# A change to a kernel

A Trainium2 kernel in raw Bass. Each change is traced through the code before it is run; then its result is given, and at the end why.

## The inputs

From the reference program:

~~~python
D_MODEL = 1024
BATCH = 1
SEQ = 256
DEPTH = 2
N_MIXERS = 2
HEAD_DIM = 64
N_HEADS = D_MODEL // HEAD_DIM
N_KV = 4
GQA = N_HEADS // N_KV
ROT_DIM = HEAD_DIM // 4
ROPE_THETA = 500000.0
NORM_EPS = 1e-6
Q_W = N_HEADS * HEAD_DIM
KV_W = N_KV * HEAD_DIM
CMP_LEN = 32
CMP_STRIDE = 16
CMP_HID = 4 * HEAD_DIM
SEL_BLOCK = 64
SEL_COUNT = 8
WINDOW = 256
NSA_Q_BLOCK = 32
NSA_IN = 2 * Q_W + 6 * KV_W + 3 * N_HEADS
MOBA_BLOCK = 256
MOBA_TOPK = 3
MOBA_Q_BLOCK = 8
MOBA_IN = 2 * Q_W + 2 * KV_W
N_A = (DEPTH + 1) // 2
N_B = DEPTH // 2
DEPTH_2 = 1
N_HEADS_A = 8
N_KV_A = 2
GROUP_A = N_HEADS_A // N_KV_A
N_HEADS_B = 8
WINDOW_2 = 128
WIN_BLOCK = 128
T5_BUCKETS = 32
T5_MAX_DIST = 128
GRID_W = 64
NA_ROWS = 8
NA_COLS = 16
PEER_HEADS = 8
PEER_KEYS = 128
N_EXPERTS = PEER_KEYS * PEER_KEYS
PEER_QDIM = 256
PEER_HALF = PEER_QDIM // 2
PEER_TOPK = 16
PEER_CHUNK = 128
EPS = 1e-6
NEG = -1e30
W_QA = N_HEADS_A * HEAD_DIM
W_KVA = N_KV_A * HEAD_DIM
W_B = N_HEADS_B * HEAD_DIM
def setup_inputs(seed=0):
    out = dict(first_inputs(seed))
    for name, value in second_inputs(seed + 1).items():
        if name != "x":
            out[name + "_2"] = value
    return out
def setup_inputs(seed=0):
    import zlib
    import numpy as np
    out = dict(_drawn_inputs(seed))
    spreads = {}
    factors = {'norm_g': 6.432,
     'ada_b': 2.982,
     'nsa_q_norm': 8.0,
     'nsa_k_norm': 8.0,
     'nsa_cmp_pe': 3.628,
     'nsa_cmp_b1': 8.0,
     'nsa_gate_b': 5.795,
     'moba_q_norm': 8.0,
     'moba_k_norm': 8.0,
     'norm1_g_2': 21.429,
     'sink_a_2': 8.0,
     'out_norm_a_2': 44.288,
     'out_norm_b_2': 36.448,
     'final_g_2': 8.618,
     'b_ada_2': 4.033,
     't5_table_2': 8.0,
     'rpb_b_2': 8.0,
     'norm2_g_2': 8.0,
     'w_query_2': 4.751,
     'sub_keys_2': 4.713,
     'u_experts_2': 5.243,
     'v_experts_2': 4.731}
    for name, (base, spread) in spreads.items():
        noise = np.random.default_rng([zlib.crc32(name.encode()), seed]).standard_normal(out[name].shape)
        drawn = base * np.exp(spread * noise) if base else spread * noise
        out[name] = __import__('jax').numpy.asarray(drawn.astype(out[name].dtype))
    for name, factor in factors.items():
        out[name] = (out[name] * factor).astype(out[name].dtype)
    return out
~~~

## The kernel

This version passes the check below. Parts that the changes do not touch are left out, as marked.

~~~python
from contextlib import ExitStack
import numpy as np
import concourse.bass as bass
from concourse import mybir
F32 = mybir.dt.float32
F32R = mybir.dt.float32r
I32 = mybir.dt.int32
U32 = mybir.dt.uint32
ALU = mybir.AluOpType
ACT = mybir.ActivationFunctionType
AX = mybir.AxisListType.X
P = 128
S = 256
NT = S // P
D = 1024
DC = D // P
HD = 64
NH = 16
NKV = 4
# ... lines 20 to 32 left out
WT = 512
RING = 3
ARENA = 32768
# ... lines 36 to 43 left out
PH, PK, PTOP = 8, 128, 16
# ... lines 45 to 47 left out
FIRST_ADA = 4
# ... lines 49 to 52 left out
def offsets(table):
    at, out = 0, {}
# ... lines 55 to 58 left out
COL_AT, NCOL = offsets(COLS)
# ... lines 60 to 64 left out
    def need(self, *marks):
        for m in marks:
            if m is not None and self.seen.get(m[0].name, 0) < m[1]:
                self.eng.wait_ge(m[0], m[1])
                self.seen[m[0].name] = m[1]
    def did(self, inst):
        self.count += 1
        inst.then_inc(self.sem, 1)
        return (self.sem, self.count)
    def last(self):
        return (self.sem, self.count) if self.count else None
class Load:
    def __init__(self, nc, stack, name):
        self.sem, self.n = stack.enter_context(nc.semaphore(name)), 0
    def did(self, inst):
        self.n += 16
        inst.then_inc(self.sem, 16)
        return (self.sem, self.n)
class Bank:
    def __init__(self, tensor):
        self.t, self.free = tensor, None
# ... lines 86 to 88 left out
def build(nc, st, a, dbg):
    V, A, G, T, Y = (Line(nc, st, e, n) for e, n in (
        (nc.vector, "vec"), (nc.scalar, "act"), (nc.gpsimd, "pool"), (nc.tensor, "pe"), (nc.sync, "sp")))
    ve, ac, po, pe, sy = nc.vector, nc.scalar, nc.gpsimd, nc.tensor, nc.sync
    def sb(name, shape, dt=F32):
        return st.enter_context(nc.sbuf_tensor(name, shape, dt))
    arena = sb("arena", [P, ARENA])
    top = [0]
    def carve(shape, stack, dt=F32):
        n = int(np.prod(shape[1:]))
        at = top[0]
# ... lines 100 to 110 left out
    def load(dst, src, name, eng=None):
# ... lines 112 to 117 left out
    banks = [Bank(st.enter_context(nc.psum_tensor(f"bank{i}", [P, 512], F32))) for i in range(8)]
    turn = {"proj": 0, "spare": 0}
    spare_pair = [2]
    def proj_bank():
        b = banks[(0, 1, 6, 7)[turn["proj"] % 4]]
        turn["proj"] += 1
        return b
# ... lines 125 to 130 left out
        for _ in range(n):
            pe.matmul(b.t[:, 0:S], ident[:], ident[:].unsqueeze(1).broadcast_to([P, NT, P]), start=True, stop=True)
    later, pe_us = [], [0.0]
# ... lines 134 to 141 left out
    def soon(work, delay=0.0, summed=False):
        item = Pending(work, pe_us[0] + delay, summed)
        later.append(item)
        return item
    def run_later(all_of_them=False, sums=True):
        while True:
            due = [item for item in later if (all_of_them and (sums or not item.summed)) or item.due <= pe_us[0]]
            for item in due:
                item.run()
            if not due or not all_of_them:
                return
# ... lines 153 to 162 left out
    silu_c = sb("silu_c", [P, 2, DC])
    ada = [sb("ada0", [P, 24]), sb("ada1", [P, 24]), sb("ada2", [P, 48])]
    gate_row = [sb(f"gate_row{i}", [P, D]) for i in range(2)]
    ones = sb("ones", [P, P])
    mod_a = sb("mod_a", [P, DC])
# ... lines 168 to 171 left out
    for name in ("u", "v"):
        split[name] = [[sb(f"{name}_{part}{k}", [P, D], F32R) for k in range(2)] for part in ("hi", "lo")]
# ... lines 174 to 176 left out
    st.callback(layers.close)
    raw_all = sb("raw", [P, 4, D])
    ring = [raw_all[:].rearrange("p a n -> p (a n)")] + [carve([P, DC * WT], layers) for i in range(RING - 1)]
    hT = carve([P, DC, S], layers)
    def col(name, lo=0, hi=None):
        s, e = COL_AT[name]
        return cols[:, s + lo:(e if hi is None else s + hi)]
# ... lines 184 to 188 left out
    slot_load = [Load(nc, st, f"ld_ring{i}") for i in range(RING)]
    slot_free = [[] for _ in range(RING)]
    streamed = [0]
    class Tile:
        def __init__(self, src, chunks, width):
            self.src, self.chunks, self.width = src, chunks, width
        def load(self, e):
            self.slot = streamed[0] % RING
            streamed[0] += 1
            e.need(*slot_free[self.slot])
            slot_free[self.slot] = None
            self.w = ring[self.slot][:, 0:self.chunks * self.width].rearrange("p (c n) -> p c n", c=self.chunks)
            self.mark = slot_load[self.slot].did(e.eng.dma_start(self.w, self.src.rearrange("(c p) n -> p c n", p=P)))
    def load_all(tiles):
        for tile in tiles:
            tile.load(A)
    QUARTERS = 4
# ... lines 206 to 221 stand in the diff
    G.need(m_z)
    m_ident = G.did(po.affine_select(out=ident[:], in_=ident[:], compare_op=ALU.not_equal, fill=1.0, base=0,
                                     pattern=[[-1, P]], channel_multiplier=1))
    m_z = G.did(po.memset(causal[:], 0.0))
    m_p = G.did(po.memset(pow_half[:], -0.5))
    m_ones = G.did(po.memset(ones[:], 1.0))
    m_c0 = G.did(po.memset(cmp_mask[:], 0.0))
# ... lines 229 to 247 left out
    for t in range(NT + 1):
        m = V.did(ve.tensor_scalar(ang[:, 0, t, :], freq[:], posf[:, t:t + 1], None, ALU.mult))
# ... lines 250 to 259 left out
    m = V.did(ve.tensor_scalar(ang[:, 1], ang[:, 0], float(1.0 / two_pi), magic, ALU.mult, ALU.add))
    V.need(m)
    m = V.did(ve.tensor_scalar(ang[:, 1], ang[:, 1], -magic, None, ALU.add))
    for p in parts:
        V.need(m)
        m = V.did(ve.scalar_tensor_tensor(out=ang[:, 0], in0=ang[:, 1], scalar=-p, in1=ang[:, 0], op0=ALU.mult,
                                          op1=ALU.add))
# ... lines 267 to 270 left out
    m = V.did(ve.scalar_tensor_tensor(out=ang[:, 2], in0=ang[:, 0], scalar=-1.0, in1=ang[:, 0], op0=ALU.mult,
                                      op1=ALU.min))
    V.need(m)
    m_r = V.did(ve.tensor_scalar(ang[:, 2], ang[:, 2], float(np.pi / 2), None, ALU.add))
# ... lines 275 to 280 left out
    m_rope = V.did(ve.tensor_scalar(sind[:, :, 0:HALF], sind[:, :, HALF:ROT], -1.0, None, ALU.mult))
    A.need(m_cols)
    A.did(ac.activation(silu_c[:, 0, :], col("c"), ACT.Silu))
    m_silu = A.did(ac.activation(silu_c[:, 1, :], col("c_2"), ACT.Silu))
# ... lines 285 to 287 left out
    probsT = [carve([P, 512], layers) for _ in range(2)]
    CHUNKS = 3
    chunks_at = top[0]
    chunk_buf = [carve([P, D], layers) for _ in range(CHUNKS)]
    chunk_load = [Load(nc, st, f"ld_chunk{i}") for i in range(CHUNKS)]
    chunk_free, chunk_mark, chunk_count = [None] * CHUNKS, [None] * CHUNKS, {"asked": 0, "used": 0}
    silu_row, silu_mark, silu_read = carve([P, D], layers), [None], [None]
    ld_silu = Load(nc, st, "ld_silu")
    def load_silu(layer, e):
        e.need(silu_read[0])
        return ld_silu.did(e.eng.dma_start(silu_row, a["c_rows"][layer // 2:layer // 2 + 1].broadcast_to([P, D])))
# ... lines 299 to 301 left out
    def ask_chunks():
        while chunk_count["asked"] < min(len(ADA_ORDER), chunk_count["used"] + CHUNKS):
            i, n = chunk_count["asked"] % CHUNKS, chunk_count["asked"]
            Y.need(chunk_free[i])
            chunk_mark[i] = chunk_load[i].did(sy.dma_start(chunk_buf[i], a["ada_t"][n]))
            chunk_count["asked"] += 1
    ada_mark, gate_read = {}, [None, None]
    gate_kept = nc.dram_tensor("gate_kept", (4, 2, 512), F32, kind="Internal").ap()
    st_gate, ld_gate = Load(nc, st, "st_gate"), Load(nc, st, "ld_gate")
    def gate_of(layer, j):
        return 1 if layer == 1 or j >= 6 else 0
    def ada_steps(layer, j):
        bias = col("ada_b", 24 * layer, 24 * layer + 24) if layer < 2 else col("b_ada_2")
        for c in range(4 * j, 4 * j + 4):
# ... lines 316 to 321 left out
            m = V.did(ve.tensor_tensor_reduce(out=chunk_buf[i], in0=chunk_buf[i], in1=silu_row, scale=1.0, scalar=0.0,
                                              op0=ALU.mult, op1=ALU.add, accum_out=ada[layer][:, c:c + 1]))
            chunk_free[i] = silu_read[0] = m
# ... lines 325 to 327 left out
        part = ada[layer][:, 4 * j:4 * j + 4]
        m_sum = V.did(ve.tensor_tensor(part, part, bias[:, 4 * j:4 * j + 4], ALU.add))
        def spread_row(m_kept):
            half = j % 6 - 4
            Y.need(m_kept, gate_read[gate_of(layer, j)])
            ada_mark[layer, j] = ld_gate.did(sy.dma_start(
                gate_row[gate_of(layer, j)][:, half * 512:(half + 1) * 512],
                gate_kept[layer if j < 6 else 3, half:half + 1].broadcast_to([P, 512])))
        if j % 6 < 4:
            ada_mark[layer, j] = m_sum
        else:
            at = layer if j < 6 else 3
            Y.need(m_sum)
# ... lines 341 to 392 stand in the diff
        m_row = load_silu(2, Y)
        def next_silu():
            make_silu(m_row)
            fillers.remove("layer 0")
        soon(next_silu, 6.0)
    def trickle(n):
# ... lines 399 to 411 left out
    def ensure(layer, js):
        while any((layer, j) not in ada_mark for j in js):
            run_later(True)
            if any((layer, j) not in ada_mark for j in js):
                trickle(8 - owed[0])
        return [ada_mark[layer, j] for j in js]
    def row_rstd(dst, src, width, marks, scratch):
        V.need(*marks)
        m = V.did(ve.tensor_tensor_reduce(out=scratch, in0=src, in1=src, scale=1.0, scalar=0.0, op0=ALU.mult,
                                          op1=ALU.add, accum_out=dst))
        V.need(m)
        m = V.did(ve.tensor_scalar(dst, dst, 1.0 / width, EPS, ALU.mult, ALU.add))
        G.need(m, m_pow)
        return G.did(po.tensor_tensor(dst, dst, pow_half[:, 0:1], ALU.pow))
    def to_columns(src, marks):
        out = []
        for half in range(2):
            b = spare_bank()
            T.need(b.free, *marks)
            for i in range(4):
                c = 4 * half + i
# ... lines 433 to 435 left out
    def scaled_columns(t, factor, shift=None):
        def put(half, bank, m_t):
            e = A if half else V
            e.need(m_t)
            for i in range(4):
                c = 4 * half + i
                dst, src = hT[:, c, t * P:(t + 1) * P], bank[:, i * P:(i + 1) * P]
                add = None if shift is None else shift[:, c:c + 1]
                if half:
                    m = A.did(ac.activation(dst, src, ACT.Identity, scale=factor[:, c:c + 1],
                                            bias=0.0 if add is None else add))
                elif add is None:
                    m = V.did(ve.tensor_scalar(dst, src, factor[:, c:c + 1], None, ALU.mult))
                else:
                    m = V.did(ve.tensor_scalar(dst, src, factor[:, c:c + 1], add, ALU.mult, ALU.add))
# ... lines 451 to 453 left out
    h_mark = [None] * NT
    second_turn = [None]
    def modulated(layer, norm, shift, scale):
        scratch, m_scaled = (probs_three[:, 0:D], scores_pair), [None] * NT
        def normalised(t):
            m = row_rstd(stat[:, t:t + 1], x[:, t, :], D, [x_mark[t]], scratch[t])
            A.need(m)
            m_scaled[t] = A.did(ac.activation(scratch[t], x[:, t, :], ACT.Identity, scale=stat[:, t:t + 1], bias=0.0))
        turned = {}
        def turn(t):
            turned[t] = to_columns(scratch[t], [m_scaled[t], m_ident])
        def place(t):
            put, h_mark[t] = scaled_columns(t, mod_a, ada[layer][:, shift:shift + DC]), []
            for half, (b, m) in enumerate(turned[t]):
                b.free = put(half, b.t, m)
                h_mark[t].append(b.free)
        def turn_over(t):
            turn(t)
            place(t)
        def first_norm():
            V.need(A.last(), G.last())
            normalised(0)
        def factors():
            V.need(*ensure(layer, range(shift // 4, shift // 4 + 4)))
            m_mod = V.did(ve.scalar_tensor_tensor(out=mod_a[:], in0=ada[layer][:, scale:scale + DC], scalar=1.0,
                                                  in1=norm, op0=ALU.add, op1=ALU.mult))
            V.need(m_mod)
            A.need(m_mod)
        def turn_first():
            h_mark[:] = [None] * NT
            turn(0)
        def place_first():
            place(0)
# ... lines 487 to 493 stand in the diff
        ts = slice(t * P, (t + 1) * P)
        A.need(h_read[0], *(marks or h_mark[t]))
        m = A.did(ac.activation(h_hi[:, :, ts], hT[:, :, ts], ACT.Copy))
        lo.need(m)
        h_split[t] = lo.did(lo.eng.tensor_tensor(h_lo[:, :, ts], hT[:, :, ts], h_hi[:, :, ts].bitcast(F32), ALU.subtract))
    class Parts:
# ... lines 500 to 504 left out
        def step(self, n=1):
            w, m_w, slot = self.tile.w, self.tile.mark, self.tile.slot
            for q in range(len(self.parts), min(len(self.parts) + n, self.n)):
                s = split_turn[0] % 4
                split_turn[0] += 1
                raw, c = (w[:, :, q * P:(q + 1) * P], DC) if self.by_column else (w[:, 2 * q:2 * q + 2, :], 2)
                hi, lo = (quad[s][x].rearrange("p (c n) -> p c n", c=c) for x in range(2))
                A.need(m_w, split_read[s])
                m = A.did(ac.activation(hi, raw, ACT.Copy))
                e = self.lo[q]
                e.need(m)
                self.marks.append(e.did(e.eng.tensor_tensor(lo, raw, hi.bitcast(F32), ALU.subtract)))
                self.parts.append((hi, lo, s))
                if q + 1 == self.n:
                    slot_free[slot] = self.marks
    def products(pairs, dst, first, last):
        for n, (x, y) in enumerate(pairs):
            inst = pe.matmul(dst, x, y, start=first and n == 0, stop=last and n == len(pairs) - 1)
# ... lines 523 to 525 left out
    def settle_use(b, second, steps):
        trickle(steps)
        b.free = second() if callable(second) else second
    def second_tile_turn():
        second_turn[0].run()
        split_h(1, V)
    def project(tile, lo, width, use, ahead=None, loads=()):
        w, first_tile = tile.w[:, :, lo:lo + width], h_mark[NT - 1] is None
        for t in range(NT):
            b = proj_bank()
            T.need(b.free, tile.mark, *h_mark[t])
            for c in range(DC):
                if first_tile and (t, c) == (0, 5):
                    second_tile_turn()
                last = pe.matmul(b.t[:, 0:width], hT[:, c, t * P:(t + 1) * P], w[:, c, :], start=c == 0,
                                 stop=c == DC - 1)
            slot_free[tile.slot] = [m := T.did(last)]
            pe_us[0] += 7.0 * width / WT
            run_later()
            if ahead:
                ahead.step(2)
            settle_use(b, use(t, b.t[:, 0:width], m), 2 if width == WT else 1)
        load_all(loads)
    def project_split(tile, use, ahead=None, loads=()):
        for t in range(NT):
            b = proj_bank()
# ... lines 552 to 570 left out
    def project_cols(tile, lo, width, use, loads=()):
# ... lines 572 to 584 left out
    def project_cols_split(tile, use, ahead=None, loads=(), steps=2):
# ... lines 586 to 602 left out
    def project_cols_by_tile(tile, use, ahead=None, loads=(), steps=8):
# ... lines 604 to 606 left out
        for t in range(NT):
            T.need(*h_mark[t])
            for i in range(WT // P):
                dst = pair[i // 2].t[:, (i % 2) * S + t * P:(i % 2) * S + (t + 1) * P]
# ... lines 611 to 618 left out
        slot_free[tile.slot] = [m := T.did(last)]
# ... lines 620 to 709 left out
    def add_outputs(head, n, v_dims, probs):
        c, half = head // 2, slice(HD * (head % 2), HD * (head % 2) + HD)
# ... lines 712 to 716 left out
    def attend(branches, q_of, bias_of, first_of, causal_keys, marks, v_marks, begin, done, tail, loads, fills, sink=None):
        spare_pair[0] = 4
# ... lines 719 to 725 left out
        def heads(p, par):
            _, _, lo, hi, _ = pairs[p]
# ... lines 728 to 739 left out
        def exponentials(p):
            t, w, lo, hi, _ = pairs[p]
# ... lines 742 to 761 left out
        def normalise(p):
# ... lines 763 to 776 left out
            for par in range(2):
# ... lines 778 to 781 left out
                else:
                    for j in range(512 // w):
                        half = part[:, j * w:(j + 1) * w]
                        m = V.did(ve.tensor_scalar(half, half, sc[:, 2 * j + par:2 * j + par + 1], None, ALU.mult))
                m_nm[p, par] = m
        def turned(p):
# ... lines 788 to 818 left out
        for p in range(n + 2):
# ... lines 820 to 823 left out
            if p == 1:
                fill_wait(fills[0], banks[6])
# ... lines 826 to 830 left out
            if p >= n:
                fill_wait(fills[2], banks[3])
# ... lines 833 to 836 left out
            if p == 1:
                fill_wait(fills[1], banks[7])
# ... lines 839 to 845 left out
        spare_pair[0] = 2
    oz_mark = [None] * NT
    def times_z(zT):
        def done(t, m):
            V.need(m)
            out = []
            for half in range(2):
                cs, ts = slice(4 * half, 4 * half + 4), slice(t * P, (t + 1) * P)
# ... lines 854 to 858 left out
    def gated_out(first, second, layer, tmp, rstd=None):
# ... lines 860 to 862 left out
        def add_rows(j, t, n, b, m):
            row_of_gate, dst = gate_row[gate][:, j * 512:(j + 1) * 512], x[:, t, j * 512:(j + 1) * 512]
# ... lines 865 to 890 left out
        def rest(begin_next, turn_next, place_next, loads):
# ... lines 892 to 894 left out
            fill_wait(2, banks[3])
# ... lines 896 to 898 left out
            for t in range(NT):
                x_hi, x_lo = (h[:, :, t * P:(t + 1) * P] for h in (h_hi, h_lo))
                for n, cs in enumerate(halves):
                    b = proj_bank()
                    T.need(b.free, h_split[t])
                    for c in cs:
                        if (t, c) == (NT - 1, DC - 3):
                            fill_wait((2, 2, 4)[layer], banks[4])
# ... lines 907 to 910 left out
                        last = products(three(x_hi[:, c, :], x_lo[:, c, :], hi[:, c % 2, :], lo[:, c % 2, :]), b.t[:],
                                        c == cs[0], c == cs[-1])
# ... lines 913 to 918 left out
                pe_us[0] += 5.5
                if t == 0:
                    begin_next()
                    load_all(loads)
# ... lines 923 to 935 left out
    def columns(src, at, width=WT):
        return src[:, at:at + width]
# ... lines 938 to 941 left out
    kv0 = Tile(columns(w_in, at_kv), DC, WT)
    q0 = Parts(columns(w_in, at_q), WT, False, [V] * 4)
    cmp0 = Parts(columns(w_in, at_cmp, NKV * HD), NKV * HD, True, [V] * 2)
    kv1 = Parts(columns(w_in, at_kv + WT), WT, False, [V] * 4)
    w1_tiles = [Tile(a["nsa_cmp_w1"][i], NPAIR, CMP_HID) for i in range(2)]
    cmp1 = Parts(columns(w_in, at_cmp + NKV * HD, NKV * HD), NKV * HD, True, [V] * 2)
    q1 = Parts(columns(w_in, at_q + WT), WT, False, [V] * 4)
    gate_src = columns(w_in, at_gate, HD).rearrange("(c p) n -> p c n", p=P)
    z0, z1 = (Parts(columns(w_in, at_z + j * WT), WT, True, [V] * 4) for j in range(2))
    out0, out1 = Tile(columns(w_out, 0), DC, WT), Parts(columns(w_out, WT), WT, False, [V] * 4)
    w_in, w_out = a["moba_w_in"], a["moba_w_out"]
    moba_kv = Tile(columns(w_in, D), DC, WT)
    moba_q0, moba_q1 = (Parts(columns(w_in, j * WT), WT, False, [V] * 4) for j in range(2))
    moba_z0, moba_z1 = (Parts(columns(w_in, D + WT + j * WT), WT, True, [V] * 4) for j in range(2))
    moba_out0, moba_out1 = Tile(columns(w_out, 0), DC, WT), Parts(columns(w_out, WT), WT, False, [V] * 4)
    w_in, w_out = a["w_in_2"], a["w_out_2"]
    wa, wk = HA * HD, KVA * HD
    qa, ka_va = Tile(columns(w_in, 0), DC, WT), Tile(columns(w_in, wa, 2 * wk), DC, 2 * wk)
    qb, kb = (Parts(columns(w_in, wa + 2 * wk + j * WT), WT, True, [V] * 4) for j in range(2))
    vb_tile = Parts(columns(w_in, wa + 2 * wk + 2 * WT), WT, False, [V] * 4)
    mix_out0, mix_out1 = Tile(columns(w_out, 0), DC, WT), Parts(columns(w_out, WT), WT, False, [V] * 4)
    query0 = Tile(columns(a["w_query_2"], 0), DC, WT)
# ... lines 964 to 990 stand in the diff
        assert top[0] == LAYER_ROOM, top[0]
        qT = carve([P, NH // 2, S], s0)
        kTs = [carve([P, NKV, S], s0) for i in range(2)]
        vs = [carve([P, NT, NKV * HD], s0) for i in range(2)]
        bufs = [(carve([P, 6 * P], s0), carve([P, 512], s0)) for t in range(NT)]
        qbufs = [(b[0][:, 0:512], b[1]) for b in bufs]
# ... lines 997 to 1015 left out
        m_fold = V.did(ve.tensor_tensor(fold, ident[:, 0:HD], ident[:, HD:P], ALU.add))
# ... lines 1017 to 1026 left out
        def cmp_inputs(i, tile, ahead, loads):
            project_cols_split(tile, x2_use(i), ahead, loads)
            V.need(V.last(), m_pe, xpe_read[0])
            for g in range(NKV):
                flat = x2[:, g, :]
                for c0 in (0, 8):
                    src = x2[:, g, c0:c0 + 8 * NCMP].rearrange("p (n c) -> p c n", c=8)
                    m = V.did(ve.tensor_tensor(xpe[:, c0:c0 + 8, g, 0:NCMP], src,
                                               pe_sb[:, i, c0:c0 + 8].unsqueeze(2).broadcast_to([P, 8, NCMP]), ALU.add))
            xpe_mark[0] = m
        halves_read = [None]
        def two_column_tiles(b, stationary, moving, n):
            for c in range(n):
                half = slice(HD * (c % 2), HD * (c % 2) + HD)
                last = pe.matmul(b.t[half, 0:S], stationary(c), moving(c), start=c < 2, stop=c >= n - 2,
                                 skip_group_check=True)
# ... lines 1043 to 1047 left out
        def cmp_hidden(i):
            w1 = w1_tiles[i]
            b = proj_bank()
            T.need(b.free, w1.mark, xpe_mark[0], mz3)
            m = two_column_tiles(b, lambda c: xpe[:, c, :, :].rearrange("p g n -> p (g n)"), lambda c: w1.w[:, c, :], NPAIR)
            slot_free[w1.slot] = [m]
# ... lines 1054 to 1057 left out
            def fold_hidden():
# ... lines 1059 to 1065 left out
                for hb in range(2):
                    m = A.did(ac.activation(hid[:, hb, :, 0:NCMP],
                                            b2.t[:, hb * HD:(hb + 1) * HD].rearrange("p (g n) -> p g n", g=NKV)[:, :, 0:NCMP],
                                            ACT.Gelu_apprx_tanh, bias=col("nsa_cmp_b1", 2 * i + hb, 2 * i + hb + 1)))
                b2.free = hid_mark[0] = m
                pe_us[0] += 0.6
# ... lines 1072 to 1074 left out
        def cmp_outputs(i):
            b = banks[4 + i]
# ... lines 1077 to 1081 left out
            if i == 0:
                m_power = head_power(b.t[:, 0:HD], 1, kc_t[:], [m])
                _, mk = head_norm(b.t[:, 0:HD], kc_n[:, 0:HD], 1, row("nsa_k_norm", 0, HD), NT, 1.0, kc_t[:], m_power)
# ... lines 1085 to 1098 left out
        def kv_use(i):
            return kv_tile_use(kTs[i], vs[i], row("nsa_k_norm", (i + 1) * HD, (i + 2) * HD), bufs)
# ... lines 1101 to 1104 left out
        def gate_logits():
            b = proj_bank()
            T.need(b.free, m_gate_w, *[m for ms in h_mark for m in ms])
            m = two_column_tiles(b, lambda c: gate_w[:, c, :], lambda c: hT[:, c, :], DC)
            pe_us[0] += 2.0
            run_later()
            m_copied = copy_halves(b, m)
            def fold_gates():
# ... lines 1113 to 1118 left out
                pe_us[0] += 0.8
                for t in range(NT):
                    V.need(m, m_rows, gtmp_read[0])
                    m_s = V.did(ve.tensor_tensor(gtmp[:], b2.t[:, t * HD:t * HD + 3 * NH], row("nsa_gate_b"), ALU.add))
                    A.need(m_s)
                    gtmp_read[0] = A.did(ac.activation(gates[:, :, t, :], gtmp[:].rearrange("p (h b) -> p b h", b=3),
                                                       ACT.Sigmoid))
                b2.free = m_s
# ... lines 1127 to 1134 stand in the diff
        cmp_hidden(0)
        cmp_inputs(1, cmp1, q1, (w1_tiles[1], z0))
        project_split(q1, q_tile_use(qT, 1, row("nsa_q_norm"), qbufs, 30.0), z0, (z1,))
        cmp_hidden(1)
        gate_logits()
        smc = carve([P, 2, 2 * NKV, CPAD], s0)
        red = carve([P, 3, NH], s0)
# ... lines 1142 to 1144 left out
        def cmp_scores(t):
            T.need(banks[2].free, banks[3].free, cmp_mark["k"], copied["q", t])
            for g in range(NKV):
                for r2 in range(2):
                    for par in range(2):
                        h = GQA * g + 2 * r2 + par
                        half = slice(HD * par, HD * par + HD)
                        last = pe.matmul(banks[2 + par].t[:, (NKV * r2 + g) * CPAD:(NKV * r2 + g + 1) * CPAD],
                                         qT[half, h // 2, t * P:(t + 1) * P], kcT[half, g * CPAD:(g + 1) * CPAD],
                                         start=True, stop=True)
            m = T.did(last)
            pe_us[0] += 2.0
            V.need(m, m_cmask)
            for par in range(2):
                m = V.did(ve.tensor_tensor(smc[:, par], banks[2 + par].t[:, 0:2 * NKV * CPAD].rearrange("p (h n) -> p h n", n=CPAD),
                                           cmp_mask[:, t, :].unsqueeze(1).broadcast_to([P, 2 * NKV, CPAD]), ALU.add))
                banks[2 + par].free = m
# ... lines 1162 to 1171 left out
            V.need(V.did(ve.tensor_reduce(red[:, 1, :], sm3, AX, ALU.add)))
# ... lines 1173 to 1175 left out
            for par in range(2):
                r4 = red[:, 2, :].rearrange("p (a r g) -> p a r g", a=2, r=2)[:, par]
                g4 = gates[:, 0, t, :].rearrange("p (g r a) -> p a r g", a=2, r=2)[:, par]
                m = V.did(ve.tensor_tensor(r4, r4, g4, ALU.mult))
            V.need(m)
            cmp_probs[0] = V.did(ve.tensor_tensor(sm3, sm3, red[:, 2, :].unsqueeze(2).broadcast_to([P, NH, CPAD]), ALU.mult))
        def cmp_turned(t):
            T.need(cmp_probs[0], banks[4].free)
            for r in range(GQA):
                last = pe.transpose(banks[4].t[:, r * P:(r + 1) * P],
                                    smc[:, r % 2, NKV * (r // 2):NKV * (r // 2 + 1)].rearrange("p g n -> p (g n)"), ident[:])
            V.need(T.did(last))
            banks[4].free = cmp_copied[t] = V.did(ve.tensor_copy(cmp_pT[:, t], banks[4].t[:].rearrange("p (r q) -> p r q", r=GQA)))
# ... lines 1189 to 1205 left out
        spare_pair[0] = 4
        run_later(True, False)
        load_all((out1,))
        half_of = lambda h: slice(HD * (h % 2), HD * (h % 2) + HD)
        def branch(i):
            return (lambda h, w: kTs[i][half_of(h), h // GQA, 0:w],
                    lambda h, k: vs[i][:, k, (h // GQA) * HD:(h // GQA + 1) * HD], lambda h: h // GQA, gates[:, i + 1])
        tail, rest = gated_out(out0, out1, 0, [b[1] for b in bufs])
# ... lines 1214 to 1220 stand in the diff
        rest(begin, turn_first, place_first, (moba_q0, moba_q1))
        marks = all_last()
        if "x1" in dbg:
            Y.need(*x_mark)
            stores.append(load(dbg["x1"].rearrange("(t p) d -> p t d", p=P), x[:], "st_x1"))
        finish()
        meet(marks)
    bias_a_most = arena[:, BIAS_AT:BIAS_AT + 6 * 3 * P].rearrange("p (h k) -> p h k", h=6)
    bias_a_rest = hkT[:].rearrange("p i n -> p (i n)").rearrange("p (h k) -> p h k", h=HA - 6)
    bias_b = arena[:, BIAS_AT + 6 * 3 * P:ARENA].rearrange("p (t h k) -> p t h k", t=NT, h=HB)
# ... lines 1231 to 1237 left out
    with ExitStack() as s1:
# ... lines 1239 to 1246 left out
        split_h(0, V)
        project(moba_kv, 0, WT, kv_tile_use(kT, v1, row("moba_k_norm"), bufs), moba_q0)
        project_split(moba_q0, q_tile_use(qT, 0, row("moba_q_norm"), qbufs), moba_q1, (moba_z0, moba_z1))
        project_split(moba_q1, q_tile_use(qT, 1, row("moba_q_norm"), qbufs), moba_z0, (moba_out0,))
        fill_wait(4, banks[4])
        project_cols_split(moba_z0, z_cols(zT, 0), moba_z1)
        project_cols_split(moba_z1, z_cols(zT, 1))
        spare_pair[0] = 4
        run_later(True, False)
        load_all((moba_out1,))
        tail, rest = gated_out(moba_out0, moba_out1, 1, [b[1] for b in bufs])
        attend([(lambda h, w: kT[half_of(h), h // GQA, 0:w],
# ... lines 1259 to 1265 stand in the diff
            Y.need(*x_mark)
            stores.append(load(dbg["x2"].rearrange("(t p) d -> p t d", p=P), x[:], "st_x2"))
        finish()
        meet(marks)
    with ExitStack() as s2:
        w_in = a["w_in_2"]
# ... lines 1272 to 1278 left out
        def q_use(first):
            def use(i, ps, m):
                A.need(m)
                return A.did(ac.activation(qT[:, first + i, :], ps, ACT.Copy, scale=HD ** -0.5))
            return use
        split_h(0, V)
# ... lines 1285 to 1292 left out
        def v_use(dst):
            def use(t, ps, m):
                V.need(m)
                return V.did(ve.tensor_copy(dst[:, t, :], ps))
            return use
        project(ka_va, wk, wk, v_use(va))
# ... lines 1299 to 1304 left out
        m_ns = V.did(ve.tensor_scalar(nsink[:], row("sink_a_2"), -1.0, None, ALU.mult))
# ... lines 1306 to 1309 left out
        spare_pair[0] = 4
        run_later(True, False)
        load_all((mix_out1,))
# ... lines 1313 to 1319 left out
        def normed(t, m):
            A.need(m, squares_read[0])
            V.need(m)
            for half in range(2):
                bank, cs = banks[6 + half].t[:].rearrange("p (c q) -> p c q", c=4), slice(4 * half, 4 * half + 4)
                m_s = A.did(ac.activation(squares[:, cs, :], bank, ACT.Square))
                V.need(m_s)
                for c in range(4):
                    mv = V.did(ve.tensor_scalar(hT[:, 4 * half + c, t * P:(t + 1) * P], bank[:, c, :],
                                                norm_cols[:, 4 * half + c:4 * half + c + 1], None, ALU.mult))
                banks[6 + half].free = mv
            oz_mark[t] = [banks[6].free, banks[7].free]
            def sum_squares():
                b = spare_bank()
                fill_wait(1, b)
                T.need(b.free, m_s, m_ones)
                for half in range(2):
                    for c in range(4):
                        last = pe.matmul(b.t[:, half:half + 1], squares[:, 4 * half + c, :], ones[:, 0:1], start=c == 0,
# ... lines 1339 to 1341 left out
                b.free = V.did(ve.tensor_scalar(rstds[:, t, :], b.t[:, 0:2], 1.0 / (HA * HD), EPS, ALU.mult, ALU.add))
# ... lines 1343 to 1346 left out
        mix_tmp = [carve([P, 512], s2) for _ in range(NT)]
        assert top[0] <= BIAS_AT, top[0]
        tail, rest = gated_out(mix_out0, mix_out1, 2, mix_tmp, lambda t, half: rstds[:, t, half:half + 1])
        attend([(lambda h, w: kaT[half_of(h), h // (HA // KVA), 0:w] if h < HA else kbT[half_of(h), (h - HA) // 2, 0:w],
                 lambda h, k: va[:, k, (h // 4) * HD:(h // 4 + 1) * HD] if h < HA else vb[:, k, (h - HA) * HD:(h - HA + 1) * HD],
                 lambda h: h // 4 if h < HA else h, None)],
               lambda h, t: qT[half_of(h), h // 2, t * P:(t + 1) * P],
# ... lines 1354 to 1360 stand in the diff
            Y.need(*x_mark)
            stores.append(load(dbg["x3"].rearrange("(t p) d -> p t d", p=P), x[:], "st_x3"))
        finish()
        meet(marks)
    a_hi, a_lo = ([sb(f"a_{part}{k}", [P, S], F32R) for k in range(2)] for part in ("hi", "lo"))
    zpast = [gate_row[0][:, k * S:(k + 1) * S] for k in range(2)]
    def new_sem(name):
        return st.enter_context(nc.semaphore(name))
# ... lines 1369 to 1372 left out
    mat = arena[:, 0:PK * S].rearrange("p (e t) -> p e t", e=PK)
    zbank, outb = banks[0:2], banks[4:8]
# ... lines 1375 to 1392 left out
    def out_tile(b, k, slot, t):
        for n, (x, y) in enumerate(((a_hi, 0), (a_hi, 1), (a_lo, 0))):
            for h in range(2):
                last = pe.matmul(outb[2 * t + h].t[:], x[k][:, t * P:(t + 1) * P],
                                 quad[slot][y][:, h * 512:(h + 1) * 512], start=b == 0 and n == 0,
                                 stop=b == PK - 1 and n == 2, skip_group_check=True)
# ... lines 1399 to 1410 left out
    def quad_load(b, slot):
        if not isinstance(b, int):
            sy.wait_ge(s_ulo, b - 1)
        sy.dma_start(raw_all[:, slot, :], a["u"][bass.ds(b, 1)].rearrange("o p n -> (o p) n")).then_inc(s_quad[slot], 16)
    def quad_split(b, turn, slot):
        ac.wait_ge(s_quad[slot], turn * 16 + 16)
# ... lines 1417 to 1424 left out
        slot = u_slot(b)
# ... lines 1426 to 1431 left out
        slot = u_slot(b)
# ... lines 1433 to 1435 left out
        slot = u_slot(b)
# ... lines 1437 to 1444 left out
    with ExitStack() as s3:
# ... lines 1446 to 1517 left out
        def kept_block(i, k, ahead):
# ... lines 1519 to 1523 left out
            if ahead:
                if isinstance(b, int):
                    sy.wait_ge(s_ulo, b + 3)
# ... lines 1527 to 1623 left out
    def gate_copy(g):
        src, dst = gates_of(g, z_before[g], PK)
        ac.wait_ge(s_gm, g + 1)
        ac.activation(dst, src, ACT.Copy).then_inc(s_gc, 1)
    def gate_multiply(g):
        src, dst = gates_of(g, 0, z_before[g])
        ve.wait_ge(s_gelu, z_before[g] + 2)
        ve.wait_ge(s_gc, g + 1)
        ve.tensor_tensor(dst, src, dst, ALU.mult).then_inc(s_gx, 1)
# ... lines 1633 to 1642 left out
    def past_multiply(b, done):
        k = b % 2
        if done:
            ve.wait_ge(s_gelu, b + 3)
            ve.tensor_tensor(mat[:, b, 0:done], mat[:, b, 0:done], zpast[k][:, 0:done], ALU.mult).then_inc(s_past, 1)
# ... lines 1648 to 1672 left out
    def v_load(b):
        slot = V_ORDER[b % 4]
        if b >= 4:
            sy.wait_ge(s_vlo, b - 1)
        elif slot == 3:
            sy.wait_ge(s_gm, n_group)
        else:
            u_lo_ready(sy, last_u(slot))
        sy.dma_start(raw_all[:, slot, :], a["v"][b]).then_inc(s_vquad[slot], 16)
    def v_hi(b):
        slot = V_ORDER[b % 4]
# ... lines 1684 to 1692 left out
        slot = V_ORDER[b % 4]
# ... lines 1694 to 1736 left out
    sy.wait_ge(s_vlo, PK - 4 + 3)
# ... lines 1738 to 1747 left out
    for t in range(NT):
# ... lines 1749 to 1756 left out
        ve.tensor_tensor(x[:, t, :], x[:, t, :], gated, ALU.add).then_inc(s_sum, 1)
# ... lines 1758 to 1762 left out
        po.tensor_scalar(stat[:, t:t + 1], stat[:, t:t + 1], 1.0 / D, EPS, ALU.mult, ALU.add).then_inc(s_mean, 1)
# ... lines 1764 to 1767 left out
    for t in range(NT):
        ve.wait_ge(s_rstd, t + 1)
        ve.wait_ge(s_sum, t + 1)
        for h in range(2):
            part = x[:, t, h * 512:(h + 1) * 512]
            ve.scalar_tensor_tensor(out=part, in0=part, scalar=stat[:, t:t + 1], in1=final_g[:, h * 512:(h + 1) * 512],
                                    op0=ALU.mult, op1=ALU.mult).then_inc(s_normed, 1)
            sy.wait_ge(s_normed, 2 * t + h + 1)
            stores.append(load(a["out"].rearrange("(t p) d -> t p d", p=P)[t][:, h * 512:(h + 1) * 512], part,
                               f"st_out{t}{h}"))
    for m in stores:
        sy.wait_ge(*m)
def t5_buckets(rel):
    half, exact = 16, 8
# ... lines 1782 to 1786 left out
def kernel(**inputs):
# ... lines 1788 to 1794 left out
    for n, count in (("ada_b", 2), ("b_ada_2", 2)):
        for g in range(count):
            for j in (6 * g + 4, 6 * g + 5):
                at = COL_AT[n][0] + 4 * j
# ... lines 1799 to 1838 left out
~~~

## The check

Each version is built for the chip and then run in the instruction-level simulator with its race detector on. The run must end, and the outputs must be finite and agree with the reference within bounds. A version can fail by a data race, a semaphore race, a deadlock, NaN or inf, wrong values, a read of memory that it has not written, or a refusal by the build. The simulator fills memory that was never written with NaN and refuses most reads of bytes that still belong to an earlier tile.

## Change 1, to the kernel above

~~~diff
--- before.py
+++ after.py
@@ -206,16 +206,17 @@
     first_load = [[Load(nc, st, f"ld_first{j}{q}") for q in range(QUARTERS)] for j in range(FIRST_ADA)]
     first_mark = [[None] * QUARTERS for _ in range(FIRST_ADA)]
     pe_tile = arena[:, LAYER_ROOM:LAYER_ROOM + DC * WT]
+    first_tiles = [*ring, pe_tile]
     def load_first(j, q):
         src = a["ada_w"][2 * q * P:2 * (q + 1) * P, j * WT:(j + 1) * WT].rearrange("(c p) n -> p c n", p=P)
-        tile = ring[j] if j < FIRST_ADA - 1 else pe_tile
-        dst = tile[:, 2 * q * WT:2 * (q + 1) * WT].rearrange("p (c n) -> p c n", c=2)
+        dst = first_tiles[j][:, 2 * q * WT:2 * (q + 1) * WT].rearrange("p (c n) -> p c n", c=2)
         first_mark[j][q] = first_load[j][q].did(sy.dma_start(dst, src))
-    for j, q in ((0, 0), (0, 1), (0, 2), (0, 3), (3, 0), (1, 0), (2, 0), (3, 1), (1, 1), (2, 1)):
-        load_first(j, q)
+    for q in range(QUARTERS):
+        load_first(0, q)
+        load_first(2, q)
     m_x = load(x[:], a["x"].rearrange("(t p) d -> p t d", p=P), "ld_x")
-    for j, q in ((3, 2), (1, 2), (2, 2), (3, 3), (1, 3), (2, 3)):
-        load_first(j, q)
+    load_first(1, 0)
+    load_first(3, 0)
     m_rows = load(rows[:], a["rows"].broadcast_to([P, NROW]), "ld_rows")
     streamed[0] = FIRST_ADA - 1
     m_z = G.did(po.memset(ident[:], 0.0))
@@ -341,52 +342,45 @@
             m_kept = st_gate.did(sy.dma_start(gate_kept[at, j % 6 - 4].rearrange("(p i) -> p i", i=4), part))
             soon(lambda: spread_row(m_kept), 6.0, True)
     fillers = [(l, j) for l, j in ADA_TILES] + ["layer 0"] + [(2, j) for j in range(10)] + ["layer 1"] + [(2, 10), (2, 11)]
-    first_acc = [chunk_buf[0][:, 0:WT], chunk_buf[1].rearrange("p (r n) -> p r n", r=2)]
-    first_banks = (banks[5], banks[6], banks[4])
-    def first_multiply(which, q):
-        acc = first_acc[which]
+    first_last = [None, None]
+    def first_multiply(j, q):
+        acc = chunk_buf[j][:, 0:WT]
         for c in (2 * q, 2 * q + 1):
-            factor = silu_c[:, 0, c:c + 1]
-            if which == 0:
-                src = ring[0][:, c * WT:(c + 1) * WT]
-                V.need(first_mark[0][q])
-            else:
-                src = arena[:, 0:2 * DC * WT].rearrange("p (r c n) -> p r c n", r=2, c=DC)[:, :, c, :]
-                V.need(first_mark[1][q], first_mark[2][q])
+            src, factor = ring[j][:, c * WT:(c + 1) * WT], silu_c[:, 0, c:c + 1]
+            V.need(first_mark[j][q])
             if c == 0:
                 V.need(m_silu)
                 m = V.did(ve.tensor_scalar(acc, src, factor, None, ALU.mult))
             else:
-                V.need(first_last[which])
+                V.need(first_last[j])
                 m = V.did(ve.scalar_tensor_tensor(out=acc, in0=src, scalar=factor, in1=acc, op0=ALU.mult, op1=ALU.add))
-            first_last[which] = m
-        for r in ((0,), (1, 2))[which]:
-            slot_free[r] = [m]
-    first_last = [None, None]
-    def first_sums(which):
-        b, n = first_banks[which], 4 * (which + 1)
-        flat = chunk_buf[which]
-        T.need(first_last[which], m_ones)
-        for i in range(n):
-            last = pe.matmul(b.t[:, i:i + 1], flat[:, i * P:(i + 1) * P], ones[:, 0:1], start=True, stop=True)
-        chunk_free[which] = m = T.did(last)
+            first_last[j] = m
+        slot_free[j] = [m]
+    def first_sums(j):
+        T.need(first_last[j], m_ones, banks[5].free)
+        for i in range(4):
+            last = pe.matmul(banks[5].t[:, 4 * j + i:4 * j + i + 1], chunk_buf[j][:, i * P:(i + 1) * P], ones[:, 0:1],
+                             start=True, stop=True, skip_group_check=True)
+        chunk_free[j] = m = T.did(last)
         return m
-    def first_products(q):
-        j, b = FIRST_ADA - 1, first_banks[2]
-        T.need(first_mark[j][q], m_silu)
-        w = pe_tile[:, 2 * q * WT:2 * (q + 1) * WT]
+    def first_products(j, q):
+        T.need(first_mark[j][q], m_silu, banks[4].free)
+        w, at = first_tiles[j][:, 2 * q * WT:2 * (q + 1) * WT], 4 * (j - 2)
         for c in range(2):
             for i in range(4):
-                last = pe.matmul(b.t[:, i:i + 1], w[:, c * WT + i * P:c * WT + (i + 1) * P], silu_c[:, 0, 2 * q + c:2 * q + c + 1],
-                                 start=(q, c, i) == (0, 0, 0), stop=q == QUARTERS - 1 and c == 1,
-                                 skip_group_check=True)
-        return T.did(last)
-    def first_bias(which, at, n, m):
-        b = first_banks[which]
+                last = pe.matmul(banks[4].t[:, at + i:at + i + 1], w[:, c * WT + i * P:c * WT + (i + 1) * P],
+                                 silu_c[:, 0, 2 * q + c:2 * q + c + 1], start=(q, c, i) == (0, 0, 0),
+                                 stop=q == QUARTERS - 1 and c == 1, skip_group_check=True)
+        m = T.did(last)
+        if j == 2:
+            slot_free[2] = [m]
+        return m
+    def first_bias(j, m):
+        b, at = banks[5 if j < 2 else 4], 4 * (j % 2)
         V.need(m, m_cols)
-        b.free = V.did(ve.tensor_tensor(ada[0][:, at:at + n], b.t[:, 0:n], col("ada_b", 0, 24)[:, at:at + n], ALU.add))
-        for j in range(at // 4, (at + n) // 4):
-            ada_mark[0, j] = b.free
+        ada_mark[0, j] = b.free = V.did(ve.tensor_tensor(ada[0][:, 4 * j:4 * j + 4], b.t[:, at:at + 4],
+                                                         col("ada_b", 4 * j, 4 * j + 4), ALU.add))
+        return b.free
     current, owed, row_free = [], [0], [False]
     def next_row():
         row_free[0] = False
@@ -487,7 +481,7 @@
         def finish():
             normalised(1)
             second_turn[0] = soon(lambda: turn_over(1))
-        return first_norm, factors, turn_first, place_first, finish
+        return first_norm, factors, turn_first, place_first, finish, normalised, turn, turned
     h_split, h_read = [None] * NT, [None]
     split_read, split_turn = [None] * 4, [0]
     def split_h(t, lo, marks=None):
@@ -964,27 +958,78 @@
     query1, query2, query3 = (Parts(columns(a["w_query_2"], j * WT), WT, True, lo)
                               for j, lo in ((1, [V, G, V, G]), (2, [G] * 4), (3, [G] * 4)))
     with ExitStack() as s0:
-        first_norm, factors, turn_first, place_first, finish = modulated(0, col("norm_g", 0, 8), 0, 8)
-        m_srow = load_silu(0, Y)
+        _, _, _, _, _, normalised, turn_row, turned = modulated(0, col("norm_g", 0, 8), 0, 8)
+        norm_cols_0 = col("norm_g", 0, 8)
+        h_half = [[None] * 2 for _ in range(NT)]
+        def first_factors(half):
+            cs = slice(4 * half, 4 * half + 4)
+            V.need(ada_mark[0, half], ada_mark[0, 2 + half])
+            m = V.did(ve.scalar_tensor_tensor(out=mod_a[:, cs], in0=ada[0][:, 8 + 4 * half:12 + 4 * half], scalar=1.0,
+                                              in1=norm_cols_0[:, cs], op0=ALU.add, op1=ALU.mult))
+            V.need(m)
+            A.need(m)
+        def place_half(t, half):
+            b, m = turned[t][half]
+            e = A if t else V
+            e.need(m)
+            for i in range(4):
+                c = 4 * half + i
+                dst, src = hT[:, c, t * P:(t + 1) * P], b.t[:, i * P:(i + 1) * P]
+                if t:
+                    m = A.did(ac.activation(dst, src, ACT.Identity, scale=mod_a[:, c:c + 1], bias=ada[0][:, c:c + 1]))
+                else:
+                    m = V.did(ve.tensor_scalar(dst, src, mod_a[:, c:c + 1], ada[0][:, c:c + 1], ALU.mult, ALU.add))
+            b.free = h_half[t][half] = m
         for q in range(QUARTERS):
             first_multiply(0, q)
-        for q in range(2):
-            first_products(q)
+            m_scale = first_products(2, q)
+        m_shift = first_sums(0)
+        kv0.slot = streamed[0] % RING
+        streamed[0] += 1
+        Y.need(*slot_free[kv0.slot])
+        slot_free[kv0.slot] = None
+        kv0.w = ring[kv0.slot].rearrange("p (c n) -> p c n", c=DC)
+        kv0_src = kv0.src.rearrange("(c p) n -> p c n", p=P)
+        m_kv_first = Load(nc, st, "ld_kv0_first").did(sy.dma_start(kv0.w[:, 0:4], kv0_src[:, 0:4]))
+        for j, q in ((1, 1), (3, 1), (1, 2), (3, 2), (1, 3), (3, 3)):
+            load_first(j, q)
+        kv0.mark = slot_load[kv0.slot].did(sy.dma_start(kv0.w[:, 4:8], kv0_src[:, 4:8]))
+        normalised(0)
+        turn_row(0)
+        spare_pair[0] = 0
+        normalised(1)
+        turn_row(1)
+        spare_pair[0] = 2
+        first_bias(0, m_shift)
+        first_bias(2, m_scale)
+        first_factors(0)
+        for t in range(NT):
+            place_half(t, 0)
+        turn["proj"] = 2
+        kv0_banks = [proj_bank() for _ in range(NT)]
+        def kv0_products(t, half):
+            b = kv0_banks[t]
+            T.need(m_kv_first if half == 0 else kv0.mark, h_half[t][half])
+            for c in range(4 * half, 4 * half + 4):
+                last = pe.matmul(b.t[:], hT[:, c, t * P:(t + 1) * P], kv0.w[:, c, :], start=c == 0, stop=c == DC - 1,
+                                 skip_group_check=True)
+            return last
+        first_products(3, 0)
+        for t in range(NT):
+            kv0_products(t, 0)
+            first_products(3, 1 + t)
+        for q in range(QUARTERS):
             first_multiply(1, q)
-        m_a = first_sums(0)
-        first_norm()
-        for q in range(2, QUARTERS):
-            m_d = first_products(q)
-            first_multiply(1, q)
-        turn_first()
-        m_bc = first_sums(1)
-        first_bias(0, 0, 4, m_a)
-        first_bias(2, 12, 4, m_d)
-        first_bias(1, 4, 8, m_bc)
-        factors()
-        place_first()
-        finish()
-        for tile in (kv0, q0, cmp0):
+        m_shift = first_sums(1)
+        m_scale = first_products(3, QUARTERS - 1)
+        first_bias(1, m_shift)
+        first_bias(3, m_scale)
+        first_factors(1)
+        for t in range(NT):
+            place_half(t, 1)
+            h_mark[t] = h_half[t]
+        m_srow = load_silu(0, Y)
+        for tile in (q0, cmp0):
             tile.load(Y)
         make_silu(m_srow)
         ask_chunks()
@@ -1127,8 +1172,16 @@
                 gate_mark[0] = gtmp_read[0]
             fold_turn[0] = soon(fold_gates, 1.5)
         fold_turn = [None]
-        split_h(0, V)
-        project(kv0, 0, WT, kv_use(0), q0, (kv1,))
+        for t in range(NT):
+            split_h(t, V)
+        use_kv0 = kv_use(0)
+        for t in range(NT):
+            slot_free[kv0.slot] = [m := T.did(kv0_products(t, 1))]
+            pe_us[0] += 3.5
+            run_later()
+            q0.step(2)
+            settle_use(kv0_banks[t], use_kv0(t, kv0_banks[t].t[:], m), 2)
+        load_all((kv1,))
         project_split(q0, q_tile_use(qT, 0, row("nsa_q_norm"), qbufs), cmp0, (w1_tiles[0],))
         cmp_inputs(0, cmp0, kv1, (cmp1,))
         project_split(kv1, kv_use(1), cmp1, (q1,))
@@ -1214,7 +1267,7 @@
         attend([branch(0), branch(1)], lambda h, t: qT[half_of(h), h // 2, t * P:(t + 1) * P],
                causal_bias, lambda h: 3e38, True, [copied["q"], copied["k"], m_causal], [copied["v"]], cmp_values, times_z(zT),
                tail, (moba_kv,), (4, 3, 1))
-        first_norm, factors, turn_first, place_first, finish = modulated(1, col("norm_g", 8, 16), 0, 8)
+        first_norm, factors, turn_first, place_first, finish, *_ = modulated(1, col("norm_g", 8, 16), 0, 8)
         def begin():
             first_norm()
             factors()
@@ -1259,7 +1312,7 @@
                  lambda h, k: v1[:, k, (h // GQA) * HD:(h // GQA + 1) * HD], lambda h: h // GQA, None)],
                lambda h, t: qT[half_of(h), h // 2, t * P:(t + 1) * P],
                causal_bias, lambda h: 3e38, True, [copied["q"], copied["k"]], [copied["v"]], lambda t: None, times_z(zT), tail, (qa, biases), (1, 3, 1))
-        first_norm, factors, turn_first, place_first, finish = modulated(2, col("norm1_g_2"), 0, 8)
+        first_norm, factors, turn_first, place_first, finish, *_ = modulated(2, col("norm1_g_2"), 0, 8)
         rest(begin, turn_first, place_first, (ka_va, qb))
         marks = all_last()
         if "x2" in dbg:
@@ -1354,7 +1407,7 @@
                bias_of, lambda h: nsink[:, h:h + 1] if h < HA else 3e38, False, [*m_ready, *biases.marks], [m_vb], lambda t: None,
                normed, tail, (query0,), (2, 5, 1), sink=row("sink_a_2"))
         run_later(True)
-        first_norm, factors, turn_first, place_first, finish = modulated(2, col("norm2_g_2"), 24, 32)
+        first_norm, factors, turn_first, place_first, finish, *_ = modulated(2, col("norm2_g_2"), 24, 32)
         rest(begin, turn_first, place_first, (query1, query2))
         marks = all_last()
         if "x3" in dbg:
~~~

### Trace

1. Hunks in order.
- H1: adds `first_tiles`; the early loads become tiles 0 and 2 (all quarters), `x`, then (1,0) and (3,0). Touches `ring[0..2]`, `pe_tile`, `first_load[j][q]`.
- H2: `first_multiply(j)` accumulates `ring[j]` into `chunk_buf[j][:, 0:512]` for j = 0, 1. `first_sums(j)` writes `banks[5]` columns 4j..4j+3. `first_products(j)` writes `banks[4]` columns 4(j-2).. for j = 2, 3. `first_bias(j)` writes `ada[0][:, 4j:4j+4]` and sets `b.free`.
- H3: `modulated` also returns `normalised`, `turn`, `turned`.
- H4: new opening of layer 0: `first_factors`, `place_half`, a split load of `kv0` into `ring[0]` (new semaphore `ld_kv0_first`), `spare_pair` toggled, `turn["proj"] = 2`, `kv0_products`; `first_norm` is dropped; `load_silu(0, Y)` moves later.
- H5: `split_h` for both tiles; the second half of the `kv0` projection is written out.
- H6 to H8: `*_` in three unpackings.

2. Are all sixteen quarters loaded, and before they are waited on? H1 loads eight of tiles 0 and 2, plus (1,0) and (3,0). H4 loads (1,1..3) and (3,1..3). `first_products(3, 1 + t)` and `first_multiply(1, q)` are traced after that loop, so no `first_mark` is None. Each quarter has its own semaphore, waited at 16.

3. Slot of `kv0`: `streamed[0] = 3`, so slot 0, then 4. `Y.need(*slot_free[0])` takes the mark of `first_multiply(0, 3)`, c = 7, the last VectorE read of `ring[0]`; each step waits on `first_last[j]`, so all eight reads are complete. That instruction needs only (0,q), issued earlier on the sync queue, and `m_silu`, a ScalarE activation: no cycle. `kv0.w` is [128, 8, 512]; halves 0:4 and 4:8 are waited through `m_kv_first` and `kv0.mark` separately. `q0` gets slot 1 and waits on `slot_free[1]` (VectorE, c = 7 of tile 1); `cmp0` gets slot 2 and waits on the mark of `first_products(2, 3)`. `kv1` gets slot 0 after `slot_free[0]` holds the t = 1 matmul mark; the Trainium skill, "PSUM — Partial Sum Buffer", states that matmuls complete in program order, so t = 0 is covered too.

4. `banks[4]` groups. Tile 2: `start` only at (q, c, i) = (0,0,0); columns 1..3 find cleared bits and overwrite, later chunks add. Eight chunks, `stop` at q = 3, c = 1. Does the `start` of tile 3 spoil it? `first_products(3, 0)` waits `banks[4].free`, set by `first_bias(2, …)`, which has already read columns 0:4. It clears the bits of the bank, then columns 4..7 overwrite and accumulate over q = 0, 1, 2, 3. Between them run matmuls to banks 6 and 7, and `first_sums(1)` to bank 5; none touches bank 4. `first_bias(3)` reads `at = 4`, matching `4 * (3 - 2)`.

5. `banks[5]`. `first_sums(0)` writes columns 0..3, each a single matmul with `start=True`; only bits are cleared, data stays. `first_bias(0)` reads 0:4 after `m_shift`. `first_sums(1)` waits `banks[5].free`, then writes 4..7, read by `first_bias(1)` with `at = 4`. The sums contract `chunk_buf[j][:, i*128:(i+1)*128]` over partitions, giving `ada` column 4j+i, as does `first_products` for tiles 2 and 3. `chunk_free[0]` and `[1]` are set by these sums; `chunk_free[2]` stays None and `chunk_buf[2]` is unused here. The old two-row accumulator started at `chunk_buf[1]` with 1024 columns, also leaving it untouched.

6. Modulation indices. Shift is `ada[0][:, 0:8]` (tiles 0, 1), scale is `[:, 8:16]` (tiles 2, 3). `first_factors(0)` waits `ada_mark[0,0]` and `[0,2]` and reads 8:12; `first_factors(1)` waits `[0,1]` and `[0,3]` and reads 12:16. `A.need(m)` on the later VectorE count covers both `mod_a` and the shift columns for ScalarE.

7. Banks of the turned rows. `spare_bank` is left out. `cmp_scores` and the resets to 2 fit a pair starting at `spare_pair[0]`: t = 0 in banks 2, 3 and t = 1 in banks 0, 1. `place_half` reads `turned[0][half]` on VectorE and `turned[1][half]` on ScalarE, four different banks, each after the transpose mark of that half. Both set `b.free`. With `turn["proj"] = 2`, `(0, 1, 6, 7)[2]` and `[3]` give banks 6, 7; the counter ends at 4, so the next projection takes bank 0, and the printed projections wait on `b.free`, which `place_half(1, 0)` has set.

8. Name clash? H4 binds `turn` from `modulated` as `turn_row`, so `turn["proj"]` is still the dict. `norm_cols_0` is new. `begin` refers to `first_norm` and `factors`, bound at H6 before it is called.

9. `kv0_products` omits `b.free`: does anything earlier use banks 6 and 7? In the old code bank 6 held `first_sums(1)`; now no printed line writes either before. The group opens at c = 0 with `start`, stays open while other matmuls go to other banks, and closes at c = 7 in H5. Between lie lines 991 to 1129, mostly left out; the printed ones are definitions, carved buffers and one VectorE add. Half 0 returns no mark, but half 1 is marked by `T.did`, and `h_half[t][1]` is set before H5 is traced.

10. Dropped wait: `V.need(A.last(), G.last())` from `first_norm`. `normalised(0)` writes `scratch[0]` and `stat` after `x_mark[0]`. At this point ScalarE has printed only the two Silu activations, and VectorE already waited `m_silu`, the later of them. GpSimd has run setup memsets and selects on `ident`, `causal`, `ones`, `cmp_mask`; `row_rstd` waits `m_pow` itself and `turn` waits `m_ident`. The definitions of `probs_three` and `scores_pair` are left out, so an overlap with a GpSimd target cannot be formed; the old `normalised(1)` for this layer now simply runs earlier, on the second scratch and `stat[:, 1:2]`. The ScalarE write of `scratch[t]` follows the VectorE reduce through the `row_rstd` chain.

11. `h_mark[t] = h_half[t]` is a two-mark list, as before. `split_h(t, V)` waits both on ScalarE; the VectorE subtract waits the ScalarE copy, which transitively follows all `hT` writes of that tile. The old `second_tile_turn` did `split_h(1, V)` inside `project`; H5 does it explicitly. `second_turn[0]` is set by `finish()` of later layers before use.

12. H5 repeats the body of `project`: `run_later`, `q0.step(2)` twice (four parts), `settle_use(…, 2)`, then `load_all((kv1,))`. `pe_us` grows 3.5 per tile instead of 7, which moves when deferred work is traced, not its waits. `pe_tile` readers end at `first_products(3, 3)`, which VectorE waits on in `first_bias(3)`; later carved users of that arena range were ordered the same way by that mark's place ahead of the `hT` writes.

13. Weighing. No certain fault follows from the printed lines. The riskiest new accesses are the load into `ring[0]` during the opening, closed by `Y.need(*slot_free[kv0.slot])`, and the second group in `banks[4]`, closed by `T.need(…, banks[4].free)`. Residual risk lies in the left-out `spare_bank` and scratch definitions, where a race could hide. The version is expected to pass.

Verdict before the run: it passes the check (chance of passing: 72 in 100).

### Result

The version passed the check.

## Why change 1 passed

A near version failed with a data race:

~~~text
PsumBankConflict: PSUM bank conflict (core 0): DVE READ(bank4) and the earlier PE WRITE(bank4) both use PSUM bank 4, partitions 0-31, and nothing orders them: the earlier instruction is PE instruction #54 and engine DVE is only synchronized with PE instructions through #36.
Prior Instruction I-256 :  PE Matmult out=[dt.float32@bank4_set+5:[[512, 128], [1, 1]]] in=[dt.float32@silu_c_set:[[16, 128], [1, 1]], dt.float32@arena_set+18155:[[32768, 128], [1, 128]]] start_tensor_calc=False stop_tensor_calc=False tile_size=(128, 128) tile_position=(0, 0) 
[cut]
~~~

From that version to this one:

~~~diff
--- before.py
+++ after.py
@@ -358,5 +358,5 @@
         slot_free[j] = [m]
     def first_sums(j):
-        T.need(first_last[j], m_ones)
+        T.need(first_last[j], m_ones, banks[5].free)
         for i in range(4):
             last = pe.matmul(banks[5].t[:, 4 * j + i:4 * j + i + 1], chunk_buf[j][:, i * P:(i + 1) * P], ones[:, 0:1],
@@ -365,5 +365,5 @@
         return m
     def first_products(j, q):
-        T.need(first_mark[j][q], m_silu)
+        T.need(first_mark[j][q], m_silu, banks[4].free)
         w, at = first_tiles[j][:, 2 * q * WT:2 * (q + 1) * WT], 4 * (j - 2)
         for c in range(2):
~~~

The change packs two results into one PSUM bank: tiles 2 and 3 write columns 0:4 and 4:8 of `banks[4]`, and the sums of tiles 0 and 1 share `banks[5]` likewise. VectorE reads the first four columns in `first_bias`, then TensorE writes the next four.

The rule comes from the Trainium skill, "PSUM — Partial Sum Buffer": two engines on one bank and quadrant collide even at disjoint columns. The message agrees.

In the near version `first_products` waited only on `first_mark[j][q]` and `m_silu`. The message names a matmul into `bank4_set+5` with `silu_c` as an input: column 5 is `at + i` with `at = 4`, `i = 1`, so tile 3. The DVE read is `first_bias(2, m_scale)`, the first printed VectorE read of bank 4; VectorE had by then waited only on tile 2's 32 matmuls and, through `m_shift`, the four of `first_sums(0)` ("through #36", against #54).

`T.need(first_mark[j][q], m_silu, banks[4].free)` closes this: `first_bias(2, …)` sets `b.free` before `first_products(3, 0)` is traced, so tile 3 starts after the read. `banks[5].free` in `first_sums` names the same pattern on bank 5, but there `first_last[1]`, a later VectorE mark, already orders it. The kernel before the change lacked both waits, but there each of banks 5, 6 and 4 held one result, read once after its last matmul. The pass is a simulator result; the chip is not run.

The trace in hindsight. Step 4 decided it: `first_products(3, 0)` waits on `banks[4].free`, set by `first_bias(2, …)`. Step 5 named `banks[5].free`; there `first_last[1]` already gave the order. Step 4 argued from cleared bits rather than the bank conflict, yet named the right line.



Step 7 guessed banks 2, 3 and 0, 1 from the left-out `spare_bank`. Steps 9 and 10 rested on left-out lines: earlier users of banks 6 and 7, and the definitions of `probs_three` and `scores_pair`. Step 12 rested on unprinted users of the `pe_tile` range. The pass settles these doubts for the simulator's race detector only.

To carry over. When a change packs two matmul results into different columns of one PSUM bank and quadrant and another engine reads the first before the second is written, check that TensorE is ordered after that read before the second group, for example by a wait on that read's mark or on a later mark of that engine; disjoint columns do not separate the accesses.
